# A change to a kernel

A Trainium2 kernel in raw Bass. Each change is traced through the code before it is run; then its result is given, and at the end why.

## The inputs

From the reference program:

~~~python
D_MODEL = 1024
BATCH = 1
SEQ = 256
DEPTH = 1
DEC_BATCH = 8
DEC_SEQ = 1
PAST_LEN = 2048
PAGE_SIZE = 128
C_CONF = D_MODEL
CONF_GROUPS = 16
K_CONF = 31
D_INNER = D_MODEL
SSM_HEAD_DIM = 64
N_SSM_HEADS = D_INNER // SSM_HEAD_DIM
N_SSM_GROUPS = 4
D_STATE = 128
K_SSM = 4
CHUNK = 128
CONV_DIM = D_INNER + 2 * N_SSM_GROUPS * D_STATE
D_MIX = C_CONF + D_INNER
IN_COLS = 2 * C_CONF + D_INNER + CONV_DIM + N_SSM_HEADS
N_EXPERT_GROUPS = 4
EXPERTS_PER_GROUP = 4
N_EXPERTS = N_EXPERT_GROUPS * EXPERTS_PER_GROUP
TOP_K = 2
D_FF_EXPERT = D_MODEL // 2
PLE_DIM = 256
EPS = 1e-6
kernel_name = 'hybrid_conv_ssd_hmoe_step'
~~~

The reference program's inputs, by name, type and shape:

~~~text
x_prompt: float32 [1, 256, 1024]
x_sample: float32 [8, 1, 1024]
p_prompt: float32 [1, 1, 256, 256]
p_sample: float32 [1, 8, 1, 256]
state_conf_conv: float32 [1, 8, 30, 1024]
state_ssm_conv: float32 [1, 8, 3, 2048]
state_ssm: float32 [1, 8, 16, 64, 128]
g_mix: float32 [1, 1024]
w_in: float32 [1, 1024, 5136]
conf_dw_w: float32 [1, 31, 1024]
conf_dw_b: float32 [1, 1024]
conf_ln_g: float32 [1, 1024]
conf_ln_b: float32 [1, 1024]
ssm_conv_w: float32 [1, 4, 2048]
ssm_conv_b: float32 [1, 2048]
dt_bias: float32 [1, 16]
a_log: float32 [1, 16]
d_skip: float32 [1, 16]
ssm_norm_g: float32 [1, 1024]
w_out: float32 [1, 2048, 1024]
g_ffn: float32 [1, 1024]
w_rg: float32 [1, 1024, 4]
b_rg: float32 [1, 4]
w_re: float32 [1, 1024, 16]
b_re: float32 [1, 16]
w_gate_e: float32 [1, 16, 1024, 512]
w_up_e: float32 [1, 16, 1024, 512]
w_down_e: float32 [1, 16, 512, 1024]
g_ple: float32 [1, 1024]
w_ple_gate: float32 [1, 1024, 1024]
w_ple: float32 [1, 256, 1024]
g_final: float32 [1024]
~~~

## The kernel

This version passes the check below. Parts that the changes do not touch are left out, as marked.

~~~python
from contextlib import ExitStack
import math
import numpy as np
import concourse.bass as bass
from concourse import mybir
ALU = mybir.AluOpType
ACT = mybir.ActivationFunctionType
AX = mybir.AxisListType
F32 = mybir.dt.float32
I32 = mybir.dt.int32
P = 128
D = 1024
KD = D // P
NPR = 256
NSM = 8
T = NPR + NSM
KC = 31
KS = 4
NH = 16
HD = 64
NG = 4
NX = 16
Q = 128
NE = 16
CAP = 64
MAXQ = -(-T // CAP)
PAIRS = NE // 2
FF = 512
EPS = 1e-6
SLOT = 2048
MIXR = 3
STATES = 4
MOER = 12
AHEAD = 6
NWIN = 20
NWOUT = 8
PLE_FIRST = 5
MOE_SLOT = [8, 4, 5, 6, 7, 9, 10, 11, 3, 0, 1, 2]
W_IN_ORDER = [(c[0], int(c[1])) for c in "g0 x0 x1 g1 x2 x3 g2 g3 x4 x5 g4 g5 x6 x7 g6 g7 z0 z1 z2 z3".split()]
PE_CONV = [4, 5, 6, 7]
SEQ = [(kind, i, q) for kind, i in W_IN_ORDER[:16] for q in range(2)]
SEQ += [("c", 4, 0), ("c", 5, 0), ("z", 0, 0), ("z", 0, 1), ("c", 6, 0), ("z", 1, 0), ("c", 7, 0), ("z", 1, 1)]
SEQ += [("z", i, q) for i in (2, 3) for q in range(2)]
POS = {item: n for n, item in enumerate(SEQ)}
NFIRST = 32
NSEQ = len(SEQ)
BANK = [n % 4 if n < NFIRST - 4 else n % 2 for n in range(NSEQ)]
BEFORE = [max((m for m in range(n) if BANK[m] == BANK[n]), default=-1) for n in range(NSEQ)]
SLOT_DONE = [POS[kind, i, 1] + 1 for kind, i in W_IN_ORDER]
AFTER_ITEM = [range(34, 36), range(36, 38)] + [range(36 + i, 37 + i) for i in range(2, 8)]
Z_SILU = POS["z", 3, 0]
NORM_BANK = [None, 4, 0, 4, 5]
TOK = [(0, 128), (128, 128), (256, 8)]
PRM = {}
# ... lines 55 to 59 left out
NPRM = _at
def build(nc, xT, pT, w_in, w_dt, w_out, w_moe, w_router, b_router, w_pleg, w_ple, params, hparams,
          conf_s, ssm_s, state_s, yT, conf_p_out, ssm_p_out, h_p_out, conf_s_out, ssm_s_out, h_s_out):
    with ExitStack() as ctx:
        def sb(name, shape, dt=F32):
            return ctx.enter_context(nc.sbuf_tensor(name, shape, dt))
        def sem(name):
            return ctx.enter_context(nc.semaphore(name))
# ... lines 68 to 85 left out
        cbm = sb("cbm", [P, 2, NG, P])
        mexp = sb("mexp", [P, 2, 4, P])
        ea = sb("ea", [P, 4, P])
        prod = sb("prod", [P, 256])
        asg = sb("asg", [P, 2, 2, T])
        cdec = sb("cdec", [P, 4])
        hp = sb("hp", [NH, 2])
        hs_all = sb("hs", [P, 6, T])
        hs = hs_all[0:NH, :, :]
        htok = sb("htok", [P, 6, NH])
        chd = sb("chd", [P, KD, 16])
        dtx = sb("dtx", [P, KD, NSM])
        wdt = sb("wdt", [P, KD, NH])
        scratch = ring[:, 4:MOER, :].rearrange("p a b -> p (a b)")
        state = scratch[:, 0:4096].rearrange("p (j b n) -> p j b n", j=STATES, b=NSM)
        x4 = scratch[:, 4096:6200].rearrange("p (q i t) -> p q i t", q=2, i=4)
        outer = [scratch[:, at:at + 1024].rearrange("p (b n) -> p b n", b=NSM) for at in (8192, 9216, 6200)]
        glu_s = scratch[:, 10240:12224].rearrange("p (j k b) -> p j k b", j=KD, k=KC)
        pr_s = xraw_s[:, :, :, :].rearrange("p a b c -> p (a b c)")
        taps = ring[:, 3, :].rearrange("p (q i r m) -> p q i r m", q=2, i=4, r=8)
        tap_w = ea[:, 0, :].rearrange("p (q i r) -> p q i r", q=4, i=4)
        rest = cat[:, 13:16, :].rearrange("p a b -> p (a b)")
        last_p = rest[:, 0:NX * (KS - 1)].rearrange("p (m k) -> p m k", m=NX)
        last_s = rest[:, 48:48 + NX * (KS - 1) * NSM].rearrange("p (m k b) -> p m k b", m=NX, k=KS - 1)
        last_g = rest[:, 432:432 + KD * (KC - 1)].rearrange("p (j k) -> p j k", j=KD)
        zs = scratch[:, 12224:12224 + KD * T].rearrange("p (j n) -> p j n", j=KD)
        acs = asg[:, :, :, :].rearrange("p a b n -> p (a b n)")[:, 0:8 * Q].rearrange("p (q r n) -> p q r n", q=2, r=4)
        bc_keep = prod[0:64, 0:P]
        bc_cols = prod[:, P:P + 64]
        bbc = glu[:, :, :].rearrange("p a b -> p (a b)")[:, 0:2048].rearrange("p (q b n) -> p q b n", q=2, b=NSM)
        cbc = scratch[:, 14336:16384].rearrange("p (q b n) -> p q b n", q=2, b=NSM)
        x0 = xraw[:, :, :].rearrange("p a b -> p (a b)")
        xdt = x0[:, 0:2 * D].rearrange("p (c n) -> p c n", c=2)
        xdec = x0[:, 2 * D:4 * D].rearrange("p (c n) -> p c n", c=2)
        a0 = xbc[:, :, :].rearrange("p a b -> p (a b)")
        utok = a0[:, 0:3 * D].rearrange("p (t n) -> p t n", t=3)
        sel = a0[:, 3072:3456].rearrange("p (t n) -> p t n", t=3)
        selw = a0[:, 3456:3840].rearrange("p (t n) -> p t n", t=3)
        xgt = a0[:, 0:D]
        xg = x0[:, 0:1024].rearrange("p (c n) -> p c n", c=KD)
        ysb = x0[:, 1024:2048].rearrange("p (c n) -> p c n", c=KD)
        row1 = x0[:, 1024:2048].rearrange("p (b n) -> p b n", b=2)
        silu_e = x0[:, 2048:2560]
        hid = x0[:, 2560:3072]
        hidt = x0[:, 3072:3584].rearrange("p (k n) -> p k n", k=4)
        c0 = glu[:, :, :].rearrange("p a b -> p (a b)")
        selt = c0[:, 0:T]
        seltmp = c0[:, 384:768].rearrange("p (t n) -> p t n", t=3)
        iota_s = c0[:, 768:896]
        before = c0[:, 896:1024]
        ones = c0[:, 1024:1152]
        r0 = mexp[:, :, :, :].rearrange("p a b c -> p (a b c)")
        def small(at, *shape):
            names = ["t", "s", "e"][:len(shape)]
            n = math.prod(shape)
            return r0[:, at:at + n].rearrange(f"p ({' '.join(names)}) -> p {' '.join(names)}",
                                              **dict(zip(names[1:], shape[1:])))
# ... lines 143 to 168 left out
        glu_rows = nc.dram_tensor("glu_rows", [4, P, KC - 1 + NPR], F32, kind="Internal").ap()
        acs_rows = nc.dram_tensor("acs_rows", [NH, NPR], F32, kind="Internal").ap()
        bc_rows = nc.dram_tensor("bc_rows", [8, NSM, P], F32, kind="Internal").ap()
        u_rows = nc.dram_tensor("u_rows", [T, D], F32, kind="Internal").ap()
# ... lines 173 to 179 left out
        ps = ctx.enter_context(nc.psum_tensor("ps", [P, 8, 512], F32))
        XT = [5, 6, 2, 3]
        BC = [7, 4]
        SC = [3, 4, 7, 0]
        SC_LAST = [5, 6, 7, 2]
        flat = lambda x: x.rearrange("p a b -> p (a b)")
        tile = lambda x: x.rearrange("p (k n) -> p k n", k=4)
        ahead = [tile(flat(cat[:, 0:8, :])[:, 0:SLOT]), tile(flat(u[:, :, :])[:, 0:SLOT]), tile(a0[:, D:D + SLOT]), None]
        ahead_parts = [w_k.rearrange("p (k n) -> p k n", k=2) for w_k in w_ple_k]
        kp = lambda x: x.rearrange("p (k n) -> p k n", n=512)
        hs_part = kp(flat(hs_all[:, :, :])[:, 0:1536])
        ea_part = kp(flat(ea[:, :, :]))
        asg_part = kp(asg[:, :, :, :].rearrange("p a b n -> p (a b n)")[:, 0:1024])
        btok_part = kp(btok[:, :, :, :].rearrange("p c g n -> p (c g n)"))
        def par(name, i=0, n=None):
            a, w = PRM[name]
            return prm[:, a + i:a + i + (1 if n is None else n)]
        in_x = [sem(f"in_x{i}") for i in range(2)]
        in_small, in_conv, in_wr, in_p = [sem("in_" + n) for n in
            ("params", "conv_states", "router", "ple")]
        in_st = [sem(f"in_state{i}") for i in range(STATES)]
# ... lines 201 to 223 left out
        hrow_ready = sem("hrow_ready")
        htok_psum = sem("htok_psum")
        htok_ready = sem("htok_ready")
        xtok_psum = sem("xtok_psum")
        xtok_ready = sem("xtok_ready")
        btok_psum = sem("btok_psum")
        btok_ready = sem("btok_ready")
        last_ready = sem("last_ready")
        cb_psum = sem("cb_psum")
        cb_ready = sem("cb_ready")
        bc_psum = sem("bc_psum")
        dif_ready = sem("dif_ready")
        exp_ready = sem("exp_ready")
        ea_ready = sem("ea_ready")
        m_ready = sem("m_ready")
        ce_ready = sem("ce_ready")
        y_psum = sem("y_psum")
        st_ready = sem("st_ready")
        y_ready = sem("y_ready")
        dtx_ready = sem("dtx_ready")
        rows_kept = sem("rows_kept")
        rows_stored = sem("rows_stored")
        acs_loaded = [sem(f"acs_loaded{q}") for q in range(2)]
        b_loaded = [sem(f"b_loaded{q}") for q in range(2)]
        c_loaded = [sem(f"c_loaded{q}") for q in range(2)]
        outer_ready = sem("outer_ready")
        snew_ready = sem("snew_ready")
        y_s_ready = sem("y_s_ready")
        ycat_ready = sem("ycat_ready")
        gsq_ready = sem("gsq_ready")
        gstat = sem("gstat")
        m_out_ready = sem("m_out_ready")
        out_used = sem("out_used")
        o_psum = sem("o_psum")
        o_added = sem("o_added")
        out_conf, out_ssm_p, out_ssm_s, out_h_p, out_h_s, out_y = [sem("out_" + n) for n in
            ("conf", "ssm_p", "ssm_s", "h_p", "h_s", "y")]
        wr_ready = sem("wr_ready")
        log_psum = sem("log_psum")
        logf_ready = sem("logf_ready")
        logt_psum = sem("logt_psum")
        utok_psum = sem("utok_psum")
        utok_ready = sem("utok_ready")
        r_dve = sem("r_dve")
# ... lines 268 to 304 left out
        PLE_LOADED = [16 * (len(range(i, NWIN + NWOUT, MIXR)) + 1) for i in range(MIXR)] + [16 * 17]
# ... lines 306 to 314 left out
        def _(sp):
            def read(n):
                if n < NWIN:
                    sp.wait_ge(proj_ready, SLOT_DONE[n])
                elif n < NWIN + NWOUT // 2:
                    sp.wait_ge(out_used, n - NWIN + 1)
                else:
                    sp.wait_ge(o_psum, 2 * (n - NWIN - NWOUT // 2) + 2)
            for i in range(2):
                sp.dma_start(h[:, 4 * i:4 * i + 4, :], xT[:, 4 * i:4 * i + 4, :]).then_inc(in_x[i], 16)
            def spread_taps():
                for g in range(4):
                    n = min(8, KC - 8 * g)
                    for i in range(4):
                        w = params[32 * i:32 * i + 32, PRM["conv_w"][0]:PRM["conv_w"][0] + KD * KC]
                        w = w.rearrange("p (j k) -> p j k", j=KD)[:, PE_CONV[0]:, 8 * g:8 * g + n]
                        sp.dma_start(tap_w[32 * g:32 * g + 32, :, i, 0:n], w).then_inc(taps_loaded, 16)
            def store_glu(j):
                sp.wait_ge(glu_ready, j + 1)
                sp.dma_start(glu_rows[PE_CONV.index(j)], glu[:, j, :]).then_inc(glu_stored[PE_CONV.index(j)], 16)
            def spread_glu(j):
                q = PE_CONV.index(j)
                sp.wait_ge(glu_stored[q], 16)
                if q >= 2:
                    sp.wait_ge(proj_ready, POS["c", PE_CONV[q - 2], 0] + 1)
                else:
                    sp.wait_ge(consts, 1)
                for g in range(4):
                    n = min(NPR + 7, KC - 1 + NPR - 8 * g)
                    sp.dma_start(x4[32 * g:32 * g + 32, q % 2, :, 0:n],
                                 glu_rows[q, :, 8 * g:8 * g + n].rearrange("(i p) t -> p i t", i=4))\
                        .then_inc(x4_loaded[q % 2], 16)
# ... lines 347 to 380 left out
            def load_ahead(j):
                sp.dma_start(ahead[j], w_moe[1, j].rearrange("p (k n) -> p k n", k=4)).then_inc(ahead_loaded, 16)
            def load_part(part, j, k0, k1):
                w = w_moe[1, j][:, 512 * k0:512 * k1].rearrange("p (k n) -> p k n", n=512)
                sp.dma_start(part, w).then_inc(ahead_loaded, 16)
# ... lines 386 to 404 left out
            def load_step(pair, tiles, used):
                for j in tiles:
                    sp.wait_ge(moe_used[j], used)
                    sp.dma_start(ring[:, MOE_SLOT[j], :], w_moe[pair, j]).then_inc(moe_loaded[j], 16)
# ... lines 409 to 431 left out
        def _(pool):
# ... lines 433 to 457 left out
            def new_states(i):
                pool.wait_ge(outer_ready, i + 1)
                at = state[:, i % STATES]
                g.tensor_tensor(at, at, outer[i % 3], ALU.add).then_inc(snew_ready, 1)
                pool.wait_ge(snew_ready, i + 1)
                if 2 <= i < STATES + 2:
                    pool.wait_ge(out_h_s, 16 * i)
                    pool.wait_ge(y_s_ready, i - 1)
                    pool.dma_start(state[:, i - 2], state_s[:, STATES + i - 2]).then_inc(in_st[i - 2], 16)
                pool.dma_start(h_s_out[:, i], at).then_inc(out_h_s, 16)
            def make_taps(q):
                pool.wait_ge(taps_loaded, 16 * 16)
                if q >= 2:
                    pool.wait_ge(proj_ready, POS["c", PE_CONV[q - 2], 0] + 1)
                w = tap_w[:, q].rearrange("p i r -> p (i r)")
                g.tensor_tensor(taps[:, q % 2].rearrange("p i r m -> p (i r) m"),
                                w.unsqueeze(2).to_broadcast([P, 32, 32]), fold[:, :].unsqueeze(1).to_broadcast([P, 32, 32]),
                                ALU.mult).then_inc(taps_ready, 1)
            pool.wait_ge(in_conv, 32)
            for j in range(KD):
                if j == 2:
                    pool.wait_ge(hrow_ready, 1)
                    pool.dma_start(acs_rows[:, :], hs[:, 3, 0:NPR]).then_inc(rows_stored, 16)
                pool.wait_ge(proj_evac, POS["g", j, 1] + 1)
                g.tensor_tensor(glu[:, j, KC - 1:], asg[:, 0, j % 2, 0:NPR], asg[:, 1, j % 2, 0:NPR], ALU.mult)
# ... lines 483 to 494 left out
            def spread_b(gr):
                pool.dma_start(bbc[:, gr % 2], bc_rows[gr].unsqueeze(0).to_broadcast([P, NSM, P])).then_inc(b_loaded[gr % 2], 16)
            def spread_c(gr):
                pool.dma_start(cbc[:, gr % 2], bc_rows[NG + gr].unsqueeze(0).to_broadcast([P, NSM, P]))\
                    .then_inc(c_loaded[gr % 2], 16)
# ... lines 500 to 525 left out
            pool.wait_ge(in_wr, 16)
            g.tensor_tensor(wr[:, :, 0:20], wr[:, :, 0:20], par("g_ffn", 0, KD).unsqueeze(2).to_broadcast([P, KD, 20]),
                            ALU.mult)\
                .then_inc(wr_ready, 1)
            pool.dma_start(br, b_router.rearrange("e o -> o e").to_broadcast([P, 20])).then_inc(in_wr, 16)
            pool.wait_ge(out_h_p, 16)
            pool.dma_start(pt, pT).then_inc(in_p, 16)
# ... lines 533 to 546 left out
            def gather_rows():
                g.indirect_dma_start(out=xgt, out_offset=None, in_=u_rows[:, :],
                                     in_offset=bass.IndirectOffsetOnAxis(ap=slot_tok[:, 0:1], axis=0))\
                    .then_inc(xgt_loaded, 16)
# ... lines 551 to 559 left out
        def _(act):
            a = nc.scalar
            n_self = [0]
            def link(ins):
                n_self[0] += 1
                ins.then_inc(act_self, 1)
                act.wait_ge(act_self, n_self[0])
            act.dma_start(prm[:, :], params).then_inc(in_small, 16)
            act.dma_start(wdt[:, :, :], w_dt).then_inc(in_small, 16)
            act.dma_start(hp[:, :], hparams).then_inc(in_small, 16)
            n_warm = [0]
            def load_table(func):
                if func == ACT.Ln:
                    a.preload_act_table_set("natural_log_exp_and_others")
                    return
                a.activation(warm[:, n_warm[0]:n_warm[0] + 1], eps[:, 0:1], func)
                n_warm[0] += 1
            def square(i, c, out):
                a.activation(out[:, c, :], h[:, c, :], ACT.Square).then_inc(sq_ready, 1)
            def root(i, out=None):
                act.wait_ge(stat_ready, i)
                o = ps[:, NORM_BANK[i], 0:T]
                link(a.activation(o, o, ACT.Ln, bias=eps[:, 0:1]))
                a.activation(o if out is None else out, o, ACT.Exp, scale=-0.5).then_inc(rs_ready, 1)
            act.wait_ge(consts, 1)
            load_table(ACT.Ln)
            for c in range(KD):
                act.wait_ge(in_x[c // 4], 16)
                square(1, c, cat)
            root(1)
            act.wait_ge(dt_ready, 1)
            act.wait_ge(in_small, 48)
            a.activation(hs[:, 0, :], ps[0:NH, 7, 0:T], ACT.Identity, bias=hp[:, 0:1]).then_inc(dt_act, 1)
            act.wait_ge(dt_act, 1)
            a.activation(hs[:, 1, :], hs[:, 0, :], ACT.Abs).then_inc(dt_act, 1)
            act.wait_ge(dt_act, 2)
            a.activation(hs[:, 1, :], hs[:, 1, :], ACT.Exp, scale=-1.0).then_inc(dt_act, 1)
            a.activation(hp[:, 1:2], hp[:, 1:2], ACT.Exp).then_inc(dt_act, 1)
            def evacuate(n):
                kind, i, q = SEQ[n]
                bank = BANK[n]
                if kind == "g" and i >= 2:
                    act.wait_ge(glu_ready, i - 1)
                act.wait_ge(proj_ready, n + 1)
                if kind == "g":
                    ins = a.activation(asg[:, q, i % 2, :], ps[:, bank, 0:T], ACT.Sigmoid if q else ACT.Copy)
                elif kind == "x":
                    a.activation(xraw[:, 2 * i + q, KS - 1:], ps[:, bank, 0:NPR], ACT.Copy)
                    ins = a.activation(xraw_s[:, 2 * i + q, KS - 1, :], ps[:, bank, NPR:T], ACT.Copy)
                elif kind == "c":
                    ins = a.activation(cat[:, i, 0:NPR], ps[:, bank, 0:NPR], ACT.Identity, bias=par("conv_b", i))
                else:
                    ins = a.activation(zs[:, 2 * i + q, :], ps[:, bank, 0:T], ACT.Copy if n < Z_SILU else ACT.Silu)
                ins.then_inc(proj_evac, 1)
            act.wait_ge(pool_self, 1)
            for s in range(16):
                evacuate(2 * s)
                evacuate(2 * s + 1)
                if W_IN_ORDER[s] == ("x", 7):
                    act.wait_ge(proj_evac, POS["x", 7, 1] + 1)
                    act.wait_ge(in_conv, 32)
                    a.activation(last_p, xraw[:, :, NPR:], ACT.Copy)
                    a.activation(last_s, xraw_s[:, :, 1:, :], ACT.Copy).then_inc(last_ready, 1)
                if s == 5:
                    act.wait_ge(hrow_ready, 1)
                    for c in range(2):
                        a.activation(hs[:, 4, c * Q:(c + 1) * Q], hs[:, 3, c * Q:(c + 1) * Q], ACT.Exp, scale=-1.0,
                                     bias=hs[:, 3, (c + 1) * Q - 1:(c + 1) * Q])
                    a.activation(hs[:, 4, NPR:T], hs[:, 5, NPR:T], ACT.Exp).then_inc(dt_act, 1)
            def exp_of(i):
                act.wait_ge(dif_ready, i + 1)
                a.activation(mexp[:, i % 2, :, :], mexp[:, i % 2, :, :], ACT.Exp).then_inc(exp_ready, 1)
            def exp_carry(i):
                if i > NG:
                    act.wait_ge(y_psum, i)
                a.activation(ea[:, :, :], acs[:, i % 2], ACT.Exp).then_inc(ea_ready, 1)
            def spread(i):
                c, gr = divmod(i, NG)
                if i >= 2:
                    act.wait_ge(dif_ready, i - 1)
                    if i - 2 >= NG:
                        act.wait_ge(ea_ready, i - 2 - NG + 1)
                act.dma_start(acs[:, i % 2], acs_rows[4 * gr:4 * gr + 4, c * Q:(c + 1) * Q].unsqueeze(0).to_broadcast([P, 4, Q]))\
                    .then_inc(acs_loaded[i % 2], 16)
            def decode(i):
                if i == 0:
                    act.wait_ge(dtx_ready, 1)
                act.wait_ge(in_st[i % STATES], 16 * (i // STATES + 1))
                for b in range(NSM):
                    at = state[:, i % STATES, b, :]
                    a.activation(at, at, ACT.Copy, scale=chd[:, i, 8 + b:9 + b])
                act.wait_ge(b_loaded[i // 2 % 2], 16 * (i // 4 + 1))
                if i == 2:
                    act.wait_ge(conv_s_done, 1)
                if i >= 3:
                    act.wait_ge(snew_ready, i - 2)
                for b in range(NSM):
                    ins = a.activation(outer[i % 3][:, b, :], bbc[:, i // 2 % 2, b, :], ACT.Copy, scale=dtx[:, i, b:b + 1])
                ins.then_inc(outer_ready, 1)
            for m in range(0, NX, 2):
                act.wait_ge(xconv_done, m // 2 + 1)
                a.activation(xbc[:, m:m + 2, 0:NPR], xbc[:, m:m + 2, 0:NPR], ACT.Silu).then_inc(xbc_ready, 1)
            act.wait_ge(xconv_done, NX // 2 + 1)
            act.wait_ge(conv_done, KD - len(PE_CONV))
            a.activation(xbc[:, 0:KD, NPR:T], xbc[:, 0:KD, NPR:T], ACT.Silu)
            a.activation(bc_cols.rearrange("p (m b) -> p m b", m=8), xbc[:, KD:NX, NPR:T], ACT.Silu).then_inc(xbc_ready, 1)
            act.wait_ge(rows_stored, 16)
            act.wait_ge(glu_ready, KD)
            a.activation(last_g, glu[:, :, NPR:], ACT.Copy).then_inc(last_ready, 1)
            spread(0)
            spread(1)
            evacuate(NFIRST)
            act.wait_ge(bc_psum, 1)
            a.activation(bc_keep, ps[0:64, 4, 0:P], ACT.Copy).then_inc(rows_kept, 1)
            for c in range(2):
                act.wait_ge(btok_psum, c + 1)
                a.activation(btok[:, c, :, :], ps[:, BC[c], :].rearrange("p (g n) -> p g n", g=NG), ACT.Copy)\
                    .then_inc(btok_ready, 1)
            exp_of(0)
            spread(2)
            evacuate(NFIRST + 1)
            for i in range(2 * NG):
                if i + 1 < 2 * NG:
                    exp_of(i + 1)
                    if i + 1 >= NG:
                        exp_carry(i + 1)
                    if i + 3 < 2 * NG:
                        spread(i + 3)
                if i == 6:
                    act.wait_ge(proj_evac, Z_SILU)
                    z0 = zs[:, 0:6, :]
                    a.activation(z0, z0, ACT.Silu)
                decode(i)
                for n in AFTER_ITEM[i]:
                    evacuate(n)
            load_table(ACT.Ln)
            for gr in range(NG):
                act.wait_ge(ycat_ready, gr + 1)
                a.activation(u[:, 2 * gr:2 * gr + 2, :], cat[:, 8 + 2 * gr:10 + 2 * gr, :], ACT.Square)\
                    .then_inc(gsq_ready, 1)
            for gr in range(NG):
                act.wait_ge(gstat, gr + 1)
                o = ps[:, 3 + gr, 0:T]
                ins = a.activation(o, o, ACT.Ln, bias=eps[:, 0:1])
            link(ins)
            for gr in range(NG):
                o = ps[:, 3 + gr, 0:T]
                a.activation(o, o, ACT.Exp, scale=-0.5).then_inc(g_root, 1)
            act.wait_ge(ln_xc, 1)
            act.wait_ge(out_conf, 32)
            a.activation(glu[:, :, 0:T], cat[:, 0:8, :], ACT.Square).then_inc(ln_sq, 1)
            act.wait_ge(ln_stat, 2)
            link(a.activation(ps[:, 7, 0:T], ps[:, 7, 0:T], ACT.Ln, bias=eps[:, 0:1]))
            a.activation(ps[:, 7, 0:T], ps[:, 7, 0:T], ACT.Exp, scale=-0.5).then_inc(g_root, 1)
            load_table(ACT.Silu)
            for j in range(KD):
# ... lines 716 to 727 left out
            def keep_rows(t):
                tn = TOK[t][1]
                act.wait_ge(utok_psum, t + 1)
                a.activation(utok[0:tn, t, :].rearrange("p (b n) -> p b n", b=2), ps[0:tn, 2 + 2 * t:4 + 2 * t, :],
                             ACT.Copy, scale=rs_tok[0:tn, t:t + 1]).then_inc(utok_ready, 1)
            keep_rows(0)
            keep_rows(1)
            act.wait_ge(r_dve, 1)
            a.activation(gexp, d1[:, :, 0, :], ACT.Exp).then_inc(r_act, 1)
            keep_rows(2)
            for j in range(KD):
                if j == 2:
                    act.wait_ge(r_dve, 2)
                    a.activation(e2, t1, ACT.Exp).then_inc(r_act, 1)
                if j == PLE_FIRST:
                    act.wait_ge(row_psum, 1)
# ... lines 744 to 787 left out
        def _(pe):
            mm = nc.tensor.matmul
            tr = nc.tensor.transpose
            def mean_of(x, bank, w, n0=0, n=KD):
                for k in range(n):
                    ins = mm(ps[:, bank, 0:T], w[:, :], x[:, n0 + k, 0:T], start=(k == 0), stop=(k == n - 1))
                return ins
            def mean_of_sum(i, x, last, between=None):
                bank = NORM_BANK[i]
                pe.wait_ge(sq_sum, i - 1)
                ins = mm(ps[:, bank, 0:T], mean_k[:, :], x[:, 0, :], start=True, stop=not last)
                if between:
                    between()
                for c in last:
                    pe.wait_ge(sq_ready, KD * (i - 1) + c + 1 - (KD if i == 4 else 0))
                    ins = mm(ps[:, bank, 0:T], mean_k[:, :], x[:, c, :], start=False, stop=(c == last[-1]))
                ins.then_inc(stat_ready, 1)
            def mean_square(i, x, c):
                pe.wait_ge(sq_ready, KD * (i - 1) + c + 1)
                ins = mm(ps[:, NORM_BANK[i], 0:T], mean_k[:, :], x[:, c, :], start=(c == 0), stop=(c == KD - 1))
                if c == KD - 1:
                    ins.then_inc(stat_ready, 1)
            pe.wait_ge(consts, 1)
            for c in range(KD):
                mean_square(1, cat, c)
            pe.wait_ge(in_small, 48)
            for k in range(KD):
                pe.wait_ge(u_ready, k + 1)
# ... lines 816 to 869 left out
            for hd in range(NH):
                j, q = hd // 2, HD * (hd % 2)
                ins = mm(ps[q:q + HD, 7, P + 16 * j:P + 16 * j + 16], ident[0:NH, hd:hd + 1].to_broadcast([NH, HD]),
                         hs[:, 2:6:2, NPR:T], start=True, stop=True)
            ins.then_inc(htok_psum, 1)
            project(NFIRST)
            pe.wait_ge(xbc_ready, NX // 2 + 1)
# ... lines 877 to 906 left out
            pe.wait_ge(conv_s_done, 1)
            pe.wait_ge(ea_ready, NG)
            pe.wait_ge(dif_ready, 2 * NG)
            mean_of(cat, 7, mean_k).then_inc(ln_stat, 1)
            pe.wait_ge(rows_kept, 1)
# ... lines 912 to 916 left out
            def w_out_half(n, hf):
                s = NWIN + 4 * hf + n // 2
                pe.wait_ge(mix_loaded[s % MIXR], 16 * (s // MIXR + 1))
                wv = ring[:, s % MIXR, :].rearrange("p (k n) -> p k n", k=KD)
                for k in range(KD):
                    if n == 0:
                        pe.wait_ge(a_out_ready if hf else m_out_ready, k + 1)
                    ins = mm(ps[:, n, 0:T], wv[:, k, (n % 2) * P:(n % 2 + 1) * P], cat[:, 8 * (1 - hf) + k, :],
                             start=(hf == 0 and k == 0), stop=(hf == 1 and k == KD - 1))
                    if k == KD - 1 and n % 2 and hf == 0:
                        ins.then_inc(out_used, 1)
                return ins
# ... lines 929 to 935 left out
            def raw_logits(half):
                pe.wait_ge(o_added, 4 * half + 4)
                for b in range(4):
                    c = 4 * half + b
                    ins = mm(ps[32 * b:32 * b + 32, 1, 0:T], wr[:, c, :], h[:, c, :], start=(half == 0), stop=(half == 1))
                return ins
            for n in range(KD):
                w_out_half(n, 1).then_inc(o_psum, 1)
                if n == 5:
                    pe.wait_ge(wr_ready, 1)
                    raw_logits(0)
            mean_of_sum(2, sq2, [KD - 1], lambda: raw_logits(1).then_inc(log_psum, 1))
            def turn_tokens(t):
                t0, tn = TOK[t]
                for j in range(KD):
                    pe.wait_ge(u_ready, KD + j + 1)
                    ins = tr(ps[0:tn, 2 + 2 * t + j // 4, (j % 4) * P:(j % 4 + 1) * P], u[:, j, t0:t0 + tn], ident[:, :])
                ins.then_inc(utok_psum, 1)
# ... lines 954 to 963 left out
            def ple_rows(j):
                if j >= 2:
                    pe.wait_ge(pw_ready, j - 1)
                for k in range(2):
                    ins = mm(ps[:, 3 + j % 2, 0:T], w_ple_k[k][:, j * P:(j + 1) * P], pt[:, k, :], start=(k == 0),
                             stop=(k == 1))
                ins.then_inc(pw_psum, 1)
# ... lines 971 to 986 left out
            def slot_tokens():
                for t, (_, tn) in enumerate(TOK):
                    ins = mm(ps[:, 5, 0:1], sel[0:tn, t, :], tokid[0:tn, t:t + 1], start=(t == 0), stop=(t == 2))
                ins.then_inc(tok_psum, 1)
            def turn_rows():
                for c in range(KD):
                    ins = tr(ps[:, 5 + c // 4, (c % 4) * P:(c % 4 + 1) * P], xgt[:, c * P:(c + 1) * P], ident[:, :])
                ins.then_inc(xg_psum, 1)
            def select_rows(b):
                for t, (_, tn) in enumerate(TOK):
                    ins = mm(ps[:, 5 + b, :], sel[0:tn, t, :], utok[0:tn, t, b * 512:(b + 1) * 512], start=(t == 0),
                             stop=(t == 2))
                ins.then_inc(row_psum, 1)
            def turn_selected(b):
                pe.wait_ge(row_ready[b], 1)
                for c in range(4):
                    ins = tr(ps[:, 5 + b, c * P:(c + 1) * P], row1[:, b, c * P:(c + 1) * P], ident[:, :])
                ins.then_inc(xg_psum if b else row_psum, 1)
# ... lines 1005 to 1019 left out
            def scatter(step, chunks, banks, added):
                for c in chunks:
                    if c == 0:
                        pe.wait_ge(selt_ready, step + 1)
                    if c % 4 == 0:
                        pe.wait_ge(ytok_ready[c // 4], step)
                    if c >= 4:
                        pe.wait_ge(sc_added, added + c - 3)
                    mm(ps[:, banks[c % 4], 0:T], ysb[:, c, :], selt, start=True, stop=True).then_inc(sc_psum, 1)
# ... lines 1029 to 1113 left out
        def _(dve):
            v = nc.vector
            n_self = [0]
            def link(ins):
                n_self[0] += 1
                ins.then_inc(dve_self, 1)
                dve.wait_ge(dve_self, n_self[0])
            def mark(ins):
                n_self[0] += 1
                ins.then_inc(dve_self, 1)
                return n_self[0]
            def normed(out, gain, i, out_sem):
                rs = ps[:, NORM_BANK[i], 0:T]
                dve.wait_ge(rs_ready, i)
                for j in range(KD):
                    v.scalar_tensor_tensor(out=out[:, j, :], in0=h[:, j, :], scalar=par(gain, j), in1=rs,
                                           op0=ALU.mult, op1=ALU.mult).then_inc(out_sem, 1)
            dve.wait_ge(in_small, 48)
            dve.wait_ge(in_x[0], 16)
            dve.wait_ge(in_x[1], 16)
            normed(u, "g_mix", 1, u_ready)
            X, E, DT, ACS, DEC, A = range(6)
# ... lines 1136 to 1158 left out
            def decode_conv_x():
                dve.wait_ge(in_conv, 32)
                pr = cbm[:, 0, 0:2, :].rearrange("p a (m k b) -> p (a m) k b", m=4, k=KS)
                xw = par("xconv_w", 0, NX * KS).rearrange("p (m k) -> p m k", m=NX)
                for m in (0, 8):
                    link(v.tensor_tensor(pr, xraw_s[:, m:m + 8], xw[:, m:m + 8].unsqueeze(3).to_broadcast([P, 8, KS, NSM]),
                                         ALU.mult))
                    link(v.tensor_reduce(xbc[:, m:m + 8, NPR:T], pr.rearrange("p m k b -> p m b k"), AX.X, ALU.add))
                v.tensor_tensor(xbc[:, :, NPR:T], xbc[:, :, NPR:T],
                                par("xconv_b", 0, NX).unsqueeze(2).to_broadcast([P, NX, NSM]), ALU.add)\
                    .then_inc(xconv_done, 1)
            cw = par("conv_w", 0, KD * KC)
            def decode_conv():
                dve.wait_ge(glu_ready, KD)
                prod_s = scratch[:, 6200:6200 + KD * KC * NSM]
                link(v.tensor_tensor(prod_s.rearrange("p (a b) -> p a b", b=NSM),
                                     glu_s.rearrange("p j k b -> p (j k) b"),
                                     cw.unsqueeze(2).to_broadcast([P, KD * KC, NSM]), ALU.mult))
                link(v.tensor_reduce(cat[:, 0:KD, NPR:T], prod_s.rearrange("p (j k b) -> p j b k", j=KD, k=KC), AX.X,
                                     ALU.add))
                v.tensor_tensor(cat[:, 0:KD, NPR:T], cat[:, 0:KD, NPR:T],
                                par("conv_b", 0, KD).unsqueeze(2).to_broadcast([P, KD, NSM]), ALU.add)\
                    .then_inc(conv_s_done, 1)
            def conv_x(m):
# ... lines 1183 to 1226 left out
            decode_conv()
            dve.wait_ge(htok_psum, 1)
            v.tensor_copy(chd[:, :, :], ps[:, 7, P:2 * P].rearrange("p (j n) -> p j n", j=KD))
            v.tensor_copy(htok[:, :, :], ps[:, 7, 0:6 * NH].rearrange("p (v n) -> p v n", v=6)).then_inc(htok_ready, 1)
# ... lines 1231 to 1233 left out
            def scale_x(i):
                c, hf = divmod(i, 2)
                dve.wait_ge(xtok_psum, i + 1)
                src = ps[:, XT[i], :].rearrange("p (h d) -> p h d", h=8)
                for dst, row in ((xdt, c), (xdec, 2 + c)):
                    ins = v.tensor_tensor(dst[:, c, hf * 512:(hf + 1) * 512].rearrange("p (h d) -> p h d", h=8), src,
                                          htok[:, row, hf * 8:hf * 8 + 8].unsqueeze(2).to_broadcast([P, 8, HD]), ALU.mult)
                ins.then_inc(xtok_ready, 1)
            scale_x(0)
            scale_x(1)
            for c in range(2):
                dve.wait_ge(cb_psum, c + 1)
                v.tensor_tensor(cbm[:, c, :, :], ps[:, 5 + c, :].rearrange("p (g n) -> p g n", g=NG),
                                causal.unsqueeze(1).to_broadcast([P, NG, P]), ALU.mult).then_inc(cb_ready, 1)
            dve.wait_ge(cb_ready, 2)
            def spread_done(i):
                c, gr = divmod(i, NG)
                dve.wait_ge(exp_ready, i + 1)
                v.tensor_tensor(mexp[:, i % 2, :, :], mexp[:, i % 2, :, :],
                                cbm[:, c, gr, :].unsqueeze(1).to_broadcast([P, 4, P]), ALU.mult).then_inc(m_ready, 1)
                if c == 1:
                    dve.wait_ge(ea_ready, gr + 1)
                    link(v.tensor_copy(cdec[:, :], ea[:, :, P - 1]))
                    v.tensor_tensor(ea[:, :, :], ea[:, :, :],
                                    xbc[:, 12 + gr, Q:2 * Q].unsqueeze(1).to_broadcast([P, 4, P]), ALU.mult)\
                        .then_inc(ce_ready, 1)
            def take(i):
                c, gr = divmod(i, NG)
                bank = 5 + i % 2
                dve.wait_ge(y_psum, i + 1)
                cols = slice(gr * 256, (gr + 1) * 256)
                if c == 0:
                    v.tensor_copy(hst[:, cols], ps[:, bank, 256:512]).then_inc(st_ready, 1)
                else:
                    hv = hst[:, cols].rearrange("p (r d) -> p r d", r=4)
                    link(v.tensor_tensor(hv, hv, cdec[:, :].unsqueeze(2).to_broadcast([P, 4, HD]), ALU.mult))
                    v.tensor_tensor(hst[:, cols], hst[:, cols], ps[:, bank, 256:512], ALU.add).then_inc(st_ready, 1)
                for jj in range(2):
                    j = 2 * gr + jj
                    ins = v.scalar_tensor_tensor(out=cat[:, 8 + j, c * Q:(c + 1) * Q], in0=xbc[:, j, c * Q:(c + 1) * Q],
                                                 scalar=par("d_skip", j), in1=ps[:, bank, jj * P:(jj + 1) * P],
                                                 op0=ALU.mult, op1=ALU.add)
                ins.then_inc(y_ready, 1)
            def difference(i):
                c, gr = divmod(i, NG)
                dve.wait_ge(acs_loaded[i % 2], 16 * (i // 2 + 1))
                if i >= 2:
                    dve.wait_ge(y_psum, i - 1)
                for r in range(4):
                    hd = 4 * gr + r
                    ins = v.tensor_scalar(mexp[:, i % 2, r, :], acs[:, i % 2, r, :],
                                          htok[:, 4 + c, hd:hd + 1], 0.0, ALU.add, ALU.min)
                ins.then_inc(dif_ready, 1)
            def decode(i):
                dve.wait_ge(snew_ready, i + 1)
                dve.wait_ge(c_loaded[i // 2 % 2], 16 * (i // 4 + 1))
                at = [0, 0]
                for b in range(NSM):
                    if b > 1:
                        dve.wait_ge(dve_self, at[b % 2])
                    at[b % 2] = mark(v.tensor_tensor_reduce(
                        out=pr_s[:, 256 + P * (b % 2):256 + P * (b % 2 + 1)], in0=state[:, i % STATES, b, :],
                        in1=cbc[:, i // 2 % 2, b, :], scale=1.0, scalar=0.0, op0=ALU.mult, op1=ALU.add,
                        accum_out=cat[:, 8 + i, NPR + b:NPR + b + 1]))
                dve.wait_ge(dve_self, at[1])
                v.scalar_tensor_tensor(out=cat[:, 8 + i, NPR:T], in0=xbc[:, i, NPR:T], scalar=par("d_skip", i),
                                       in1=cat[:, 8 + i, NPR:T], op0=ALU.mult, op1=ALU.add).then_inc(y_s_ready, 1)
            dve.wait_ge(xbc_ready, NX // 2 + 1)
            v.tensor_tensor(dtx[:, :, :], xbc[:, 0:KD, NPR:T], chd[:, :, 0:8], ALU.mult).then_inc(dtx_ready, 1)
            difference(0)
            for i in range(2 * NG):
                if i == NG:
# ... lines 1306 to 1318 left out
            def gate_y(gr):
                dve.wait_ge(y_s_ready, 2 * gr + 2)
                v.tensor_tensor(cat[:, 8 + 2 * gr:10 + 2 * gr, :], cat[:, 8 + 2 * gr:10 + 2 * gr, :],
                                zs[:, 2 * gr:2 * gr + 2, :], ALU.mult).then_inc(ycat_ready, 1)
# ... lines 1323 to 1330 left out
            v.tensor_tensor(cat[:, 0:8, :], cat[:, 0:8, :],
                            ps[:, 7, 0:T].unsqueeze(1).to_broadcast([P, KD, T]), ALU.subtract).then_inc(ln_xc, 1)
            for gr in range(NG):
                dve.wait_ge(g_root, gr + 1)
# ... lines 1335 to 1338 left out
            for j in range(0, KD, 2):
                v.tensor_tensor(cat[:, j:j + 2, :], cat[:, j:j + 2, :],
                                ps[:, 7, 0:T].unsqueeze(1).to_broadcast([P, 2, T]), ALU.mult).then_inc(ln_n, 1)
            def add_square(i, x, c):
                dve.wait_ge(sq_ready, KD * (i - 1) + c + 1 - (KD if i == 4 else 0))
                return v.tensor_tensor(x[:, 0, :], x[:, 0, :], x[:, c, :], ALU.add)
# ... lines 1345 to 1360 left out
            v.tensor_tensor(logit[:, 0:2, :], ps[:, 1, 264:304].rearrange("p (t n) -> p t n", t=2),
                            br.unsqueeze(1).to_broadcast([P, 2, 20]), ALU.add)
            link(v.tensor_tensor(logit[0:NSM, 2, :], ps[0:NSM, 1, 304:324], br[0:NSM, :], ALU.add))
            sets = logit.rearrange("p t (s e) -> p t s e", s=5)
            of_set = lambda x: x.unsqueeze(3).to_broadcast([P, 3, 5, 4])
            i4 = iota4.unsqueeze(1).unsqueeze(1).to_broadcast([P, 3, 5, 4])
            def first_of(x, top, d, c, low, onehot):
                link(v.tensor_reduce(top, x, AX.X, ALU.max))
                ins = v.tensor_tensor(d, x, of_set(top), ALU.subtract)
                if d is d1:
                    ins.then_inc(r_dve, 1)
                    dve.wait_ge(r_dve, 1)
                else:
                    link(ins)
                link(v.tensor_scalar(c, d, 0.0, -8.0, ALU.is_ge, ALU.mult))
                link(v.tensor_tensor(c, c, i4, ALU.add))
                link(v.tensor_reduce(low, c, AX.X, ALU.min))
                link(v.tensor_tensor(onehot, c, of_set(low), ALU.is_equal))
# ... lines 1379 to 1381 left out
            gsel = oh1[:, :, 0, :]
            by_group = gsel.unsqueeze(3).to_broadcast([P, 3, 4, 4])
            experts = lambda x: x.rearrange("p t (g e) -> p t g e", g=4)
            link(v.tensor_tensor(oh12, oh1[:, :, 1:5, :], oh2[:, :, 1:5, :], ALU.add))
            v.tensor_tensor(experts(a12), oh12, by_group, ALU.mult).then_inc(assigned, 1)
# ... lines 1387 to 1389 left out
            link(ins)
            link(v.tensor_tensor(p_both, a_both, iota16.unsqueeze(1).unsqueeze(1).to_broadcast([P, 2, 3, 16]), ALU.mult))
            link(v.tensor_tensor(dm, dm, gsel, ALU.mult))
            v.tensor_reduce(base, p_both, AX.X, ALU.add)
# ... lines 1394 to 1396 left out
            v.tensor_tensor(p_both[:, :, 0:2, :], a_both[:, :, 0:2, :],
                            ps[:, 1, 384:416].rearrange("p (t n) -> p t n", t=2).unsqueeze(1).to_broadcast([P, 2, 2, 16]),
                            ALU.mult)
            link(v.tensor_tensor(p_both[0:NSM, :, 2, :], a_both[0:NSM, :, 2, :],
# ... lines 1401 to 1408 left out
            def make_sel():
                for t in range(3):
                    ins = v.tensor_scalar(sel[:, t, :], iota_s, gs1[:, t, :], None, ALU.is_equal)
                return ins
            def add_sel():
                for t in range(3):
                    ins = v.scalar_tensor_tensor(out=sel[:, t, :], in0=iota_s, scalar=gs2[:, t, :], in1=sel[:, t, :],
                                                 op0=ALU.is_equal, op1=ALU.add)
                return ins
# ... lines 1418 to 1430 left out
            def keep_tokens(n):
                dve.wait_ge(tok_psum, n)
                v.tensor_copy(slot_tok[:, 0:1], ps[:, 5, 0:1]).then_inc(tok_ready, 1)
# ... lines 1434 to 1444 left out
            def add_rows(base, banks):
                for c in range(KD):
                    dve.wait_ge(sc_psum, base + c + 1)
                    v.tensor_tensor(h[:, c, :], h[:, c, :], ps[:, banks[c % 4], 0:T], ALU.add).then_inc(sc_added, 1)
# ... lines 1449 to 1483 left out
            def scale_gate(j):
                dve.wait_ge(gate_psum, j + 1)
                v.tensor_tensor(sg[:, j % 4, :], ps[:, j % 4, 0:T], rs_gate, ALU.mult)\
                    .then_inc(gate_scaled, 1)
# ... lines 1488 to 1509 left out
    def feat(a, n):
        a = f(a)
        return np.moveaxis(a.reshape(a.shape[:-1] + (n, P)), (-1, -2), (0, 1))
    def slots(w, k, n):
        w = f(w)
        return w.reshape(k, P, w.shape[1] // n, n).transpose(2, 1, 0, 3).reshape(-1, P, k * n)
# ... lines 1516 to 1546 left out
_OUTS = [("yT", (P, KD, T)), ("conf_p_out", (P, KD, KC - 1)), ("ssm_p_out", (P, NX, KS - 1)), ("h_p_out", (P, D)),
         ("conf_s_out", (P, KD, KC - 1, NSM)), ("ssm_s_out", (P, NX, KS - 1, NSM)), ("h_s_out", (P, KD, NSM, P))]
def kernel(**inputs):
# ... lines 1550 to 1553 left out
    for name, a in _layout(inputs).items():
        arrays[f"in_{name}"] = a
        args[name] = nc.dram_tensor(f"in_{name}", a.shape, F32, kind="ExternalInput").ap()
    for name, shape in _OUTS:
        args[name] = nc.dram_tensor(f"out_{name}", shape, F32, kind="ExternalOutput").ap()
# ... lines 1559 to 1573 left out
~~~

## The check

Each version is built for the chip and then run in the instruction-level simulator with its race detector on. The run must end, and the outputs must be finite and agree with the reference within bounds. A version can fail by a data race, a semaphore race, a deadlock, NaN or inf, wrong values, a read of memory that it has not written, or a refusal by the build. The simulator fills memory that was never written with NaN and refuses most reads of bytes that still belong to an earlier tile. The race detector takes semaphore waits and drains, with what follows from them, as order. Queue order serves between TensorE's matmuls and transposes, except in the row-tile case below; on another engine it does not order a compute instruction's write after an earlier compute instruction's read, whatever the distance. It also counts as data races, when nothing orders them, two engines on one PSUM bank and 32-partition quadrant, reads included; two matmuls from different row tiles of one tiling mode into one bank and quadrant; and two Pool instructions in which different Q7 cores both read or both write the same 16 partitions, the cores being counted from each operand's start partition. A wait on an engine's compute instruction covers its earlier compute instructions. Most reads of SBUF or PSUM bytes last written under another tensor's name are refused, padding included.

## Change 1, to the kernel above

~~~diff
--- before.py
+++ after.py
@@ -12,6 +12,7 @@
 D = 1024
 KD = D // P
 NPR = 256
+NACS = 5
 NSM = 8
 T = NPR + NSM
 KC = 31
@@ -109,7 +110,9 @@
         last_s = rest[:, 48:48 + NX * (KS - 1) * NSM].rearrange("p (m k b) -> p m k b", m=NX, k=KS - 1)
         last_g = rest[:, 432:432 + KD * (KC - 1)].rearrange("p (j k) -> p j k", j=KD)
         zs = scratch[:, 12224:12224 + KD * T].rearrange("p (j n) -> p j n", j=KD)
-        acs = asg[:, :, :, :].rearrange("p a b n -> p (a b n)")[:, 0:8 * Q].rearrange("p (q r n) -> p q r n", q=2, r=4)
+        acs_of = lambda x, q: [x.rearrange("p a n -> p (a n)")[:, 4 * Q * i:4 * Q * i + 4 * Q].rearrange("p (r n) -> p r n", r=4)
+                               for i in range(q)]
+        acs = acs_of(asg[:, :, :, :].rearrange("p a b n -> p (a b) n"), 2) + acs_of(hs_all[:, :, :], 3)
         bc_keep = prod[0:64, 0:P]
         bc_cols = prod[:, P:P + 64]
         bbc = glu[:, :, :].rearrange("p a b -> p (a b)")[:, 0:2048].rearrange("p (q b n) -> p q b n", q=2, b=NSM)
@@ -243,7 +246,8 @@
         dtx_ready = sem("dtx_ready")
         rows_kept = sem("rows_kept")
         rows_stored = sem("rows_stored")
-        acs_loaded = [sem(f"acs_loaded{q}") for q in range(2)]
+        acs_loaded = [sem(f"acs_loaded{q}") for q in range(2)] + in_x + [in_small]
+        NACS_BASE = [0, 0, 16, 16, 48]
         b_loaded = [sem(f"b_loaded{q}") for q in range(2)]
         c_loaded = [sem(f"c_loaded{q}") for q in range(2)]
         outer_ready = sem("outer_ready")
@@ -632,15 +636,15 @@
             def exp_carry(i):
                 if i > NG:
                     act.wait_ge(y_psum, i)
-                a.activation(ea[:, :, :], acs[:, i % 2], ACT.Exp).then_inc(ea_ready, 1)
+                a.activation(ea[:, :, :], acs[i % NACS], ACT.Exp).then_inc(ea_ready, 1)
             def spread(i):
                 c, gr = divmod(i, NG)
-                if i >= 2:
-                    act.wait_ge(dif_ready, i - 1)
-                    if i - 2 >= NG:
-                        act.wait_ge(ea_ready, i - 2 - NG + 1)
-                act.dma_start(acs[:, i % 2], acs_rows[4 * gr:4 * gr + 4, c * Q:(c + 1) * Q].unsqueeze(0).to_broadcast([P, 4, Q]))\
-                    .then_inc(acs_loaded[i % 2], 16)
+                if i >= NACS:
+                    act.wait_ge(dif_ready, i - NACS + 1)
+                    if i - NACS >= NG:
+                        act.wait_ge(ea_ready, i - NACS - NG + 1)
+                act.dma_start(acs[i % NACS], acs_rows[4 * gr:4 * gr + 4, c * Q:(c + 1) * Q].unsqueeze(0).to_broadcast([P, 4, Q]))\
+                    .then_inc(acs_loaded[i % NACS], 16)
             def decode(i):
                 if i == 0:
                     act.wait_ge(dtx_ready, 1)
@@ -668,6 +672,9 @@
             a.activation(last_g, glu[:, :, NPR:], ACT.Copy).then_inc(last_ready, 1)
             spread(0)
             spread(1)
+            act.wait_ge(htok_psum, 1)
+            for i in range(2, NACS):
+                spread(i)
             evacuate(NFIRST)
             act.wait_ge(bc_psum, 1)
             a.activation(bc_keep, ps[0:64, 4, 0:P], ACT.Copy).then_inc(rows_kept, 1)
@@ -676,15 +683,14 @@
                 a.activation(btok[:, c, :, :], ps[:, BC[c], :].rearrange("p (g n) -> p g n", g=NG), ACT.Copy)\
                     .then_inc(btok_ready, 1)
             exp_of(0)
-            spread(2)
             evacuate(NFIRST + 1)
             for i in range(2 * NG):
                 if i + 1 < 2 * NG:
                     exp_of(i + 1)
                     if i + 1 >= NG:
                         exp_carry(i + 1)
-                    if i + 3 < 2 * NG:
-                        spread(i + 3)
+                    if i + NACS < 2 * NG:
+                        spread(i + NACS)
                 if i == 6:
                     act.wait_ge(proj_evac, Z_SILU)
                     z0 = zs[:, 0:6, :]
@@ -1276,12 +1282,12 @@
                 ins.then_inc(y_ready, 1)
             def difference(i):
                 c, gr = divmod(i, NG)
-                dve.wait_ge(acs_loaded[i % 2], 16 * (i // 2 + 1))
+                dve.wait_ge(acs_loaded[i % NACS], NACS_BASE[i % NACS] + 16 * (i // NACS + 1))
                 if i >= 2:
                     dve.wait_ge(y_psum, i - 1)
                 for r in range(4):
                     hd = 4 * gr + r
-                    ins = v.tensor_scalar(mexp[:, i % 2, r, :], acs[:, i % 2, r, :],
+                    ins = v.tensor_scalar(mexp[:, i % 2, r, :], acs[i % NACS][:, r, :],
                                           htok[:, 4 + c, hd:hd + 1], 0.0, ALU.add, ALU.min)
                 ins.then_inc(dif_ready, 1)
             def decode(i):
~~~

### Trace

1. The diff, hunk by hunk.
 - Constant `NACS = 5`.
 - `acs` becomes a list of five [P, 4, 128] views: two in `asg`, three in `hs_all`.
 - `acs_loaded` becomes five semaphores: two of its own, `in_x[0]`, `in_x[1]` and `in_small`. `NACS_BASE = [0, 0, 16, 16, 48]` is new.
 - `exp_carry` and `spread` index by `i % NACS`, and the reuse waits move from distance 2 to distance 5.
 - After `spread(1)`, ScalarE gets `act.wait_ge(htok_psum, 1)` and spreads 2, 3 and 4.
 - `spread(2)` after `exp_of(0)` goes, and the loop spreads `i + NACS`.
 - `difference` waits with the base and reads `acs[i % NACS]`.

2. Views. `asg` is [P, 2, 2, 264], so 1056 elements flat; slots 0 and 1 take 0:512 and 512:1024, the old range. `hs_all` is [P, 6, 264], so 1584 elements; slots 2, 3 and 4 take 0:512, 512:1024 and 1024:1536. All are in bounds, need no new allocation, and carry the names `asg` and `hs_all`. The destination [P, 4, 128] matches the broadcast source [P, 4, Q]. `acs[i % NACS][:, r, :]` is [P, 128], the shape of `mexp[:, i % 2, r, :]`. The operand is fp32 in SBUF from partition 0, like the rest of that instruction. `in_x`, `in_small` and `htok_psum` are all created before their use.

3. Semaphore counts by hand.
 - i = 0 and i = 5 use slot 0: values 16 and 32; waits 0 + 16·1 and 0 + 16·2.
 - i = 1 and i = 6 use slot 1: the same.
 - i = 2 and i = 7 use `in_x[0]`, already at 16: values 32 and 48; waits 16 + 16 = 32 and 16 + 32 = 48.
 - i = 3 uses `in_x[1]`: 16 to 32; wait 32.
 - i = 4 uses `in_small`, at 48 after three startup DMAs: 48 to 64; wait 48 + 16 = 64.
 Every wait equals the full count.

4. Can an old wait be met by a new increment? The old waits are `in_x[...]` at 16 and `in_small` at 48. ScalarE itself passed `act.wait_ge(in_x[c // 4], 16)` for both and `act.wait_ge(in_small, 48)` before any spread, so the startup increments are complete before the new ones are issued. A threshold of 16 or 48 is therefore always met by the startup loads alone. The Trainium skill's DMA page warns that two in-flight DMAs on one semaphore can fill each other's count. Only i = 2 with 7, 0 with 5 and 1 with 6 share one. `spread(7)` first waits `dif_ready` 3, which follows the VectorE wait for load 2 at 32; `spread(5)` waits `dif_ready` 1 and `spread(6)` waits 2. No two share a semaphore in flight.

5. Slot reuse. `spread(5)` overwrites slot 0, whose only reader is `difference(0)`; the wait `dif_ready >= 1` covers it. `spread(6)` and `spread(7)` wait 2 and 3. The `ea_ready` branch needs i − 5 ≥ 4, which never happens below 8; is a read by `exp_carry` left exposed? `exp_carry` runs for items 4 to 7, in slots 4, 0, 1 and 2. No later spread touches them, since item 9 would be the first to reuse slot 4. The data there is ready too: `exp_of(i + 1)` has just waited `dif_ready` i + 2, and that difference waited for the load. Items 5, 6 and 7 are spread at loop trips 0, 1 and 2, well before `exp_of(5)` at trip 4.

6. The new bytes: does anything still use `hs` when spreads 2 to 4 write it on all partitions?
 - Pool's store `pool.dma_start(acs_rows[:, :], hs[:, 3, 0:NPR])` reads row 3. ScalarE waits `rows_stored` 16 before `spread(0)`, so that read has landed, and `acs_rows` is also valid as a source.
 - TensorE reads `hs[:, 2:6:2, NPR:T]` for `chd`, with `ins.then_inc(htok_psum, 1)` on the last of those matmuls. The `htok` columns at `ps[:, 7, 0:6 * NH]` are copied by VectorE behind the same `htok_psum` wait, so their TensorE producers precede that increment. A wait on an engine's compute instruction covers its earlier compute instructions, so the ScalarE wait at 1 covers all these reads.
 - ScalarE's own writes of rows 0, 1 and 4, and its read of row 5, end with `dt_act` at s == 5. Queue order alone would not protect them from a DMA. Row 4 is an input of the TensorE read, so the TensorE chain must follow them; the line where it waits is left out.
 - VectorE's preparation of the rows is in lines left out. `hrow_ready` and the TensorE reads follow it by data flow.

7. `hs_part` is another view of `hs_all[..., 0:1536]`, meant for `load_part` with expert weights. Could that load land while slots 2 to 4 are live? The call is within lines left out, so its wait is not visible. `hs_part` has three 512-column blocks and `ea_part` one, together one four-block tile, as `asg_part` and `btok_part` are two plus two. `ea` and `asg` stay live through item 7, so those loads must follow the scan. Whether `hs_part` carries its own earlier wait cannot be read here. It remains the open risk.

8. Deadlock. ScalarE now waits `htok_psum` before `evacuate(NFIRST)`. TensorE issues the `htok_psum` matmul and then `project(NFIRST)`, and `evacuate(NFIRST)` already waits `proj_ready` 33 from that projection. The new wait therefore asks for nothing that the next evacuation did not already need. What ScalarE owes TensorE before that point comes earlier in ScalarE's queue. VectorE's `decode_conv()` comes before its own `htok_psum` wait and needs only `glu_ready`. No cycle forms.

9. Loop waits. `spread(5)` at trip 0 waits `dif_ready` 1, while `exp_of(1)` just before it waited 2. At trips 1 and 2 the needed 2 and 3 are already covered by waits of 3 and 4. These waits never block. The removed `spread(2)` carried `dif_ready` 1 for the slot shared with item 0; item 2 now has its own slot, so nothing replaces it. The order of `difference(i)` against `mexp`, through `y_psum`, is untouched.

10. Weighing. Counts, slots, reuse and build legality all close. The riskiest new access is the DMA write of slots 2 to 4 over `hs`, closed by `act.wait_ge(htok_psum, 1)` after `act.wait_ge(rows_stored, 16)`. The remaining doubt is the unseen wait of the `hs_part` load, which would give a data race if it were early. The forecast is a pass.

Verdict before the run: it passes the check (chance of passing: 77 in 100).

### Result

The version passed the check. It also gave the right result on a Trainium2 chip.

## Why change 1 passed

A near version deadlocked:

~~~text
DeadlockException: Deadlock detected!
simulate(): machine quiescent with 16 timeline(s) still parked — deadlock:
  core 0 I-143: parked on SemWait { wait: SyncWait { sync_type: semaphore, id: 118, ant_name: Some("proj_ready"), wait_mode: sem_ge_imm, wait_value: Some(42), wait_reg: None }, receive_overhead_ns: 0 }
  core 0 I-1880: parked on SemWait { wait: SyncWait { sync_type: semaphore, id: 149, ant_name: Some("m_ready"), wait_mode: sem_ge_imm, wait_value: Some(6), wait_reg: None }, receive_overhead_ns: 12 }
[cut]
~~~

From that version to this one (the hunks that bear on the fault; 3 others are left out):

~~~diff
--- before.py
+++ after.py
@@ -13,5 +13,5 @@
 KD = D // P
 NPR = 256
-ACS = 5
+NACS = 5
 NSM = 8
 T = NPR + NSM
@@ -637,13 +637,13 @@
                 if i > NG:
                     act.wait_ge(y_psum, i)
-                a.activation(ea[:, :, :], acs[i % ACS], ACT.Exp).then_inc(ea_ready, 1)
+                a.activation(ea[:, :, :], acs[i % NACS], ACT.Exp).then_inc(ea_ready, 1)
             def spread(i):
                 c, gr = divmod(i, NG)
-                if i >= ACS:
-                    act.wait_ge(dif_ready, i - ACS + 1)
-                    if i - ACS >= NG:
-                        act.wait_ge(ea_ready, i - ACS - NG + 1)
-                act.dma_start(acs[i % ACS], acs_rows[4 * gr:4 * gr + 4, c * Q:(c + 1) * Q].unsqueeze(0).to_broadcast([P, 4, Q]))\
-                    .then_inc(acs_loaded[i % ACS], 16)
+                if i >= NACS:
+                    act.wait_ge(dif_ready, i - NACS + 1)
+                    if i - NACS >= NG:
+                        act.wait_ge(ea_ready, i - NACS - NG + 1)
+                act.dma_start(acs[i % NACS], acs_rows[4 * gr:4 * gr + 4, c * Q:(c + 1) * Q].unsqueeze(0).to_broadcast([P, 4, Q]))\
+                    .then_inc(acs_loaded[i % NACS], 16)
             def decode(i):
                 if i == 0:
@@ -1283,10 +1283,10 @@
             def difference(i):
                 c, gr = divmod(i, NG)
-                dve.wait_ge(acs_loaded[i % ACS], ACS_BASE[i % ACS] + 16 * (i // ACS + 1))
+                dve.wait_ge(acs_loaded[i % NACS], NACS_BASE[i % NACS] + 16 * (i // NACS + 1))
                 if i >= 2:
                     dve.wait_ge(y_psum, i - 1)
                 for r in range(4):
                     hd = 4 * gr + r
-                    ins = v.tensor_scalar(mexp[:, i % 2, r, :], acs[i % ACS][:, r, :],
+                    ins = v.tensor_scalar(mexp[:, i % 2, r, :], acs[i % NACS][:, r, :],
                                           htok[:, 4 + c, hd:hd + 1], 0.0, ALU.add, ALU.min)
                 ins.then_inc(dif_ready, 1)
~~~

The riskiest place is the agreement between ScalarE's `spread` and VectorE's `difference` on the number of slots. VectorE's block binds its own name: `X, E, DT, ACS, DEC, A = range(6)`, so `ACS` is 3 there. By Python scoping, a rule of the code, the near version's `difference` counted modulo 3 while `spread` in ScalarE's block counted modulo 5. `NACS` is bound to nothing else in the printed lines, so both sides use 5.

In the near version, `difference(6)` took slot 6 % 3 = 0 and waited for 0 + 16·(6 // 3 + 1) = 48. Slot 0 is loaded only by items 0 and 5, so `acs_loaded[0]` stops at 32 and VectorE parks. That `m_ready` 6 is missing fits, likely because `difference(6)` comes before `spread_done(5)`; the loop is partly left out. `proj_ready` 42 is likely SP's wait for the slot of z2, downstream of the same stall. The printed part of the message names no VectorE wait.

In this version `difference(6)` uses slot 1 and waits for 32, which items 1 and 6 supply. The loads over `hs` follow `act.wait_ge(rows_stored, 16)` and `act.wait_ge(htok_psum, 1)`.

The trace in hindsight. Step 3 decided it: its counts for items 0 to 7 match what `NACS` = 5 gives on both engines. No step asked whether the constant's name is rebound inside an engine's block, the one fault the near version shows; the counts simply assumed 5.

Step 7 is false in "`ea` and `asg` stay live through item 7": item 7 uses slot 7 % 5 = 2, in `hs_all`, so the last item in `asg` is 6. Its conclusion about the loads rested on left-out lines. Step 6 also rested on them for the TensorE reads behind `htok`, the TensorE wait after row 4 and VectorE's row preparation; the reads for `chd` are printed. Step 2 is wrong on a name: the tensor behind `hs_all` is allocated as `sb("hs", [P, 6, T])`, so the views carry the name `hs`; nothing in the verdict turns on it.

The pass settles the `hs_part` doubt for this build in the simulator: no race was reported.

To carry over. When a new constant is used in several engine blocks of one kernel, check that no block binds the same name locally, and then recount each semaphore wait with the value that block really sees.
